# A change to a kernel

A Trainium2 kernel in raw Bass. Each change is traced through the code before it is run; then its result is given, and at the end why.

## The inputs

From the reference program:

~~~python
D_MODEL = 1024
BATCH = 1
SEQ = 512
DEPTH = 2
DEC_BATCH = 1
DEC_SEQ = 64
PAST_LEN = 1024
CHUNK = 64
N_MIXERS = 2
N_A = (DEPTH + 1) // 2
N_B = DEPTH // 2
SGU_CHUNK = 128
D_SGU = 2 * D_MODEL
SGU_GROUP_DIM = 128
SGU_GROUPS = D_SGU // SGU_GROUP_DIM
N_HEADS = 16
Q_LORA = 384
KV_LORA = 256
NOPE_DIM = 64
ROPE_DIM = 32
V_DIM = 64
QK_DIM = NOPE_DIM + ROPE_DIM
ATTN_SCALE = 1.0 / math.sqrt(QK_DIM)
ROPE_BASE = 10000.0
Q_BLOCK = 128
D_FF = 4 * D_MODEL
EPS = 1e-6
NEG_INF = -1e30
kernel_name = 'streaming_sgu_mla_hybrid_step'
_drawn_inputs = setup_inputs
def setup_inputs(seed: int = 0) -> dict:
    key = jax.random.key(seed)
    ks = jax.random.split(key, 24)
    def nrm(k, shape, scale):
        return jax.random.normal(k, shape, jnp.float32) * scale
    def gain(k, shape):
        return 1.0 + 0.1 * jax.random.normal(k, shape, jnp.float32)
    return {
        'x_prompt': nrm(ks[0], (BATCH, SEQ, D_MODEL), 1.0),
        'x_sample': nrm(ks[1], (DEC_BATCH, DEC_SEQ, D_MODEL), 1.0),
        'cache_kv_latent': nrm(ks[2], (N_B, DEC_BATCH, PAST_LEN, KV_LORA), 1.0),
        'cache_k_rope': nrm(ks[3], (N_B, DEC_BATCH, PAST_LEN, ROPE_DIM), 1.0),
        'mix_norm_g': gain(ks[4], (DEPTH, D_MODEL)),
        'mlp_norm_g': gain(ks[5], (DEPTH, D_MODEL)),
        'sgu_w_in': nrm(ks[6], (N_A, D_MODEL, 2 * D_SGU), D_MODEL ** -0.5),
        'sgu_norm_g': gain(ks[7], (N_A, D_SGU)),
        'sgu_w_s': nrm(ks[8], (N_A, SGU_GROUPS, SGU_CHUNK, SGU_CHUNK), 0.5 * SGU_CHUNK ** -0.5),
        'sgu_b_s': gain(ks[9], (N_A, SGU_GROUPS, SGU_CHUNK)),
        'sgu_w_out': nrm(ks[10], (N_A, D_SGU, D_MODEL), D_SGU ** -0.5),
        'mla_w_in': nrm(ks[11], (N_B, D_MODEL, Q_LORA + KV_LORA + ROPE_DIM), D_MODEL ** -0.5),
        'mla_q_norm_g': gain(ks[12], (N_B, Q_LORA)),
        'mla_kv_norm_g': gain(ks[13], (N_B, KV_LORA)),
        'mla_w_uq': nrm(ks[14], (N_B, Q_LORA, N_HEADS * QK_DIM), Q_LORA ** -0.5),
        'mla_w_ukv': nrm(ks[15], (N_B, KV_LORA, N_HEADS * (NOPE_DIM + V_DIM)), KV_LORA ** -0.5),
        'mla_q_nope_g': gain(ks[16], (N_B, NOPE_DIM)),
        'mla_q_rope_g': gain(ks[17], (N_B, ROPE_DIM)),
        'mla_k_nope_g': gain(ks[18], (N_B, NOPE_DIM)),
        'mla_k_rope_g': gain(ks[19], (N_B, ROPE_DIM)),
        'mla_w_o': nrm(ks[20], (N_B, N_HEADS * V_DIM, D_MODEL), (N_HEADS * V_DIM) ** -0.5),
        'mlp_w_up': nrm(ks[21], (DEPTH, D_MODEL, D_FF), D_MODEL ** -0.5),
        'mlp_w_down': nrm(ks[22], (DEPTH, D_FF, D_MODEL), D_FF ** -0.5),
    }
def setup_inputs(seed=0):
    import zlib
    import numpy as np
    out = dict(_drawn_inputs(seed))
    spreads = {}
    factors = {'cache_k_rope': 3.539,
     'mla_q_norm_g': 8.0,
     'mla_q_nope_g': 8.0,
     'mla_q_rope_g': 8.0,
     'mla_k_nope_g': 8.0}
    for name, (base, spread) in spreads.items():
        noise = np.random.default_rng([zlib.crc32(name.encode()), seed]).standard_normal(out[name].shape)
        drawn = base * np.exp(spread * noise) if base else spread * noise
        out[name] = jnp.asarray(drawn.astype(out[name].dtype))
    for name, factor in factors.items():
        out[name] = (out[name] * factor).astype(out[name].dtype)
    return out
~~~

## The kernel

This version passes the check below. Parts that the changes do not touch are left out, as marked.

~~~python
from contextlib import ExitStack
import numpy as np
import concourse.bass as bass
from concourse import mybir
F32 = mybir.dt.float32
F32R = mybir.dt.float32r
ALU = mybir.AluOpType
ACT = mybir.ActivationFunctionType
AX_X = mybir.AxisListType.X
P = 128
D = 1024
KD = D // P
SEQ, DEC, PAST = 512, 64, 1024
T = SEQ + DEC
TH = T // 2
NT = 5
ROWS = [P] * 4 + [DEC]
CHUNK = 64
DS = 2 * D
GROUPS = DS // P
DFF = 4 * D
HEADS, NOPE, ROPE, VD = 16, 64, 32, 64
QK = NOPE + ROPE
QL, KL = 384, 256
KEYS = SEQ + PAST + DEC
KT_N = 13
# ... lines 27 to 32 left out
UNIT = 1024
SLOTS = 4
# ... lines 35 to 44 left out
PAIRS = 4
PRODUCTS = 7
QUARTER = 8 + PAIRS * PRODUCTS
POOL_LOW, DVE_LOW = (1, 2, 3, 5, 6), (0, 4)
Q_LOW = 4 + PAIRS * len(POOL_LOW) + 4
# ... lines 50 to 52 left out
F_SGU, F_MLP0, F_O = 0, 32, 32 + 4 * QUARTER
# ... lines 54 to 60 left out
L_IN = L_MLP0 + 4 * Q_LOW - 4
# ... lines 62 to 66 left out
PIECES, PV = [], []
# ... lines 68 to 79 left out
NO = 4
OUT_AFTER = {("sample", 0, 2): 0, ("prompt", 0, 3): 1, ("sample", 1, 2): 2}
def pv_of(p):
    return next(n for n, (_, _, _, pieces) in enumerate(PV) if p in pieces)
# ... lines 84 to 90 stand in the diff
    owed, outs = [], []
    for p, (item, _) in enumerate(PIECES):
        kind, a, blk = ITEMS[item]
        if p == RING - 1:
            steps += [("fill", first_ahead[-1]), ("score", first_ahead[-1])]
# ... lines 96 to 109 left out
    for v in owed[:-1]:
        steps.append(("pv", v))
        if PV[v][:3] in OUT_AFTER:
            outs.append(OUT_AFTER[PV[v][:3]])
    return steps + [("out", n) for n in outs]
ORDER = attention_order()
# ... lines 116 to 122 stand in the diff
        continue
    if _step[0] == "samples":
        ACT_ORDER += _late
        _late = []
    ACT_ORDER.append(_step)
    if _step[0] == "turn" and _late:
# ... lines 129 to 131 left out
    for step in ORDER:
# ... lines 133 to 140 left out
def build_trunk(nc, xt, gains, stream, ws, bs, sgu_gcol, sgu_grow, cache_ct, cache_krt, lat_g, q_nope_g,
                q_rope_g, k_nope_g, rope_cs, mask_rows, out_x, out_kv, out_kr, out_v):
    with ExitStack() as ctx:
        sem_of = lambda name: ctx.enter_context(nc.semaphore(name))
# ... lines 145 to 151 left out
        def place(name, shape, dt, at):
            return nc.alloc_sbuf_tensor_at(name, shape, dt, offset=at)
# ... lines 154 to 157 left out
        h_hi = place("h_hi", [P, KD, T], F32R, a_at)
        h_lo = place("h_lo", [P, KD, T], F32R, a_at + 4 * KD * T)
# ... lines 160 to 170 left out
        raw = new("raw", [P, SLOTS, UNIT])
        w_hi = new("w_hi", [P, SLOTS, UNIT], F32R)
        w_lo = new("w_lo", [P, SLOTS, UNIT], F32R)
# ... lines 174 to 192 left out
        bump = [r_at]
        def scratch(name, shape, dt=F32):
            at = bump[0]
            bump[0] += (4 * int(np.prod(shape[1:])) + 31) // 32 * 32
            assert bump[0] <= r_at + SCRATCH, name
            return place(name, shape, dt, at)
        rms_bc = scratch("rms_bc", [P, T])
        sq_sum = scratch("sq_sum", [P, T])
        act_t = scratch("act_t", [P, 2, T])
        mixed = scratch("mixed", [P, T])
# ... lines 203 to 208 stand in the diff
        rope_b = scratch("rope_b", [P, NT, HG, ROPE])
        k_sq = scratch("k_sq", [P, 2, HG * NOPE])
        q_sq = scratch("q_sq", [P, 2, HG * QK])
        k_norm = scratch("k_norm", [P, 3, HG, NOPE])
        bump[0] = r_at
        probs = scratch("probs", [P, DEEP, SEQ])
        probs_s = scratch("probs_s", [P, 2, SKEYS])
        turned = scratch("turned", [P, DEEP, SEQ])
        ident = new("ident", [P, P])
# ... lines 218 to 227 left out
        rms_tok = new("rms_tok", [P, NT])
# ... lines 229 to 244 left out
        ps = ctx.enter_context(nc.psum_tensor("ps", [P, 8, 512], F32))
        x_loaded = [sem_of(f"x_loaded{k}") for k in range(KD)]
        gains_loaded = sem_of("gains_loaded")
        const_loaded = sem_of("const_loaded")
        half_loaded = sem_of("half_loaded")
        cache_loaded = sem_of("cache_loaded")
        rows_loaded = sem_of("rows_loaded")
        stored = sem_of("stored")
# ... lines 253 to 258 stand in the diff
        lifted = sem_of("lifted")
        w_sum_set = sem_of("w_sum_set")
        t_set = sem_of("t_set")
        ones_set = sem_of("ones_set")
# ... lines 263 to 267 left out
        h_ready = sem_of("h_ready")
        x_sq = sem_of("x_sq")
        first_sq = sem_of("first_sq")
        first_sq_added = sem_of("first_sq_added")
        sq_added = sem_of("sq_added")
# ... lines 273 to 278 left out
        rms_bc_set = sem_of("rms_bc_set")
        tok_done = sem_of("tok_done")
        tok_read = sem_of("tok_read")
        pair_set = sem_of("pair_set")
# ... lines 283 to 322 left out
        vals_set = sem_of("vals_set")
# ... lines 324 to 341 left out
        out_read = sem_of("out_read")
        ds = bass.ds
        TILE_BANKS = (2, 0)
        STAT = 7
# ... lines 346 to 352 stand in the diff
        def tile_psum(slot):
            b = TILE_BANKS[slot]
# ... lines 355 to 360 stand in the diff
            return w[:, b // 2, (b % 2) * 512:(b % 2) * 512 + 512]
        def factor(i, b):
            top, low = 2 * i % SLOTS, 2 * i % SLOTS + 1
            return (ps[:, S1_BANK, :], raw[:, top, 0:512], raw[:, top, 512:UNIT], w_sum[:, i % 2, :], second_sum(i),
                    raw[:, low, 512:UNIT], raw[:, low, 0:512])[b]
# ... lines 366 to 375 left out
        def key_bank(j):
            return (7, 5, 6, 2)[j % 4]
# ... lines 378 to 403 left out
        def take_piece(eng, copy, p, g, piece_set):
            item, tiles = PIECES[p]
# ... lines 406 to 416 left out
        def _(sp):
            for u in (0, 2):
                for k in (2 * u, 2 * u + 1):
                    sp.dma_start(x[:, k, :], xt[:, k, :]).then_inc(x_loaded[k], 16)
                sp.dma_start(raw[:, u + 1, :], stream[u + 1]).then_inc(raw_loaded[u + 1], 16)
            def plain(first, end, lows):
                for unit in range(first, end):
                    sp.wait_ge(split_lo, unit - first + lows + 1)
                    sp.dma_start(raw[:, unit % SLOTS, :], stream[unit]).then_inc(raw_loaded[unit % SLOTS], 16)
            def quarter(q, unit0, low0, dve_low0, last):
                for j in range(4, 12):
                    sp.wait_ge(split_lo, q * Q_LOW + (low0 - 4 + j - 3))
                    sp.dma_start(raw[:, j % SLOTS, :], stream[q * 16 + (unit0 + j)]).then_inc(raw_loaded[j % SLOTS], 16)
                for j in range(12, 16 if last else 20):
                    i = (j - 12) // 2
                    sp.wait_ge(split_lo, q * Q_LOW + (low0 + 4 + (i + 1) * len(POOL_LOW)))
                    sp.wait_ge(low_set, q * Q_DVE_LOW + (dve_low0 + (i + 1) * len(DVE_LOW)))
                    sp.dma_start(raw[:, j % SLOTS, :], stream[q * 16 + (unit0 + j)]).then_inc(raw_loaded[j % SLOTS], 16)
# ... lines 435 to 441 left out
        def _(pool):
            loads, units = pool.alloc_register("loads"), pool.alloc_register("units")
            nc.gpsimd.memset(ident[:], 0.0).then_inc(ident_zero, 1)
# ... lines 445 to 454 left out
            def split(u, n, i, first=False, done_shift=0, high_shift=0):
                if not first:
                    pool.reg_mov(loads, i * 16 + 16)
                    pool.reg_mov(units, n + (done_shift - SLOTS + 1))
                    pool.wait_ge(ident_zero, 1)
                    pool.wait_ge(unit_done, units)
                pool.wait_ge(raw_loaded[u], 16 if first else loads)
                nc.gpsimd.tensor_scalar(w_hi[:, u, :], raw[:, u, :], 1.0, 0.0, ALU.mult, ALU.add).then_inc(split_hi, 1)
# ... lines 463 to 469 stand in the diff
                for u in range(SLOTS):
                    split(u, i * SLOTS + u, i)
            def low_unit(j, cast):
                u = j % SLOTS
                pool.wait_ge(w_cast, cast)
                nc.gpsimd.tensor_tensor(w_lo[:, u, :], raw[:, u, :], w_hi[:, u, :].bitcast(F32),
                                        ALU.subtract).then_inc(split_lo, 1)
            def quarter(q, cast0, last):
                for j in range(4):
                    low_unit(j, q * Q_CAST + (cast0 + j + 1))
                for i in range(PAIRS):
                    for b in POOL_LOW:
                        pool.wait_ge(w_cast, q * Q_CAST + (cast0 + 4 + PRODUCTS * i + b + 1))
                        nc.gpsimd.tensor_tensor(block_of(w_lo, b), factor(i, b), block_of(w_hi, b).bitcast(F32),
                                                ALU.subtract).then_inc(split_lo, 1)
# ... lines 485 to 492 left out
            def rope_products(tiles, rows):
# ... lines 494 to 499 left out
                nc.gpsimd.tensor_tensor(a, part, table(0, 0, ROPE), ALU.mult).then_inc(q_step, 1)
                nc.gpsimd.tensor_tensor(b[:, :, :, 0:h], part[:, :, :, h:ROPE], table(1, 0, h),
                                        ALU.mult).then_inc(q_step, 1)
                nc.gpsimd.tensor_tensor(b[:, :, :, h:ROPE], part[:, :, :, 0:h], table(1, h, ROPE),
                                        ALU.mult).then_inc(q_step, 1)
            with pool.Fori(0, NG, 1) as g:
                pool.wait_ge(q_read, g * NT + NT)
                pool.wait_ge(rms_q_set, g + 1)
                for t in range(NT):
# ... lines 509 to 511 left out
                    nc.gpsimd.tensor_tensor(q3, q3, w3, ALU.mult).then_inc(q_step, 1)
                pool.wait_ge(q_step, g * 11 + 5)
                for steps, tiles, rows in ((8, slice(0, 4), P), (11, slice(4, 5), DEC)):
                    rope_products(tiles, rows)
                    pool.wait_ge(q_step, g * 11 + steps)
                    nc.gpsimd.tensor_tensor(q_tok[0:rows, tiles, :, NOPE:QK], rope_a[0:rows, tiles],
                                            rope_b[0:rows, tiles], ALU.add).then_inc(q_ready, 1)
                for u in range(SLOTS):
                    split(u, g * SLOTS + (U_GRP + SLOTS + u), g + (U_GRP + SLOTS) // SLOTS, **LATER)
                for i, (_, _, blk) in enumerate(PROMPT):
# ... lines 522 to 527 left out
                    nc.gpsimd.tensor_scalar(row, row, inv_sums[:, at:at + 1], None, ALU.mult).then_inc(scaled, 1)
# ... lines 529 to 535 left out
        def _(pe):
            filled, freed = pe.alloc_register("filled"), pe.alloc_register("freed")
            def three(out, l_hi, l_lo, r_hi, r_lo, first, last):
                nc.tensor.matmul(out, l_hi, r_hi, start=first, stop=False)
                nc.tensor.matmul(out, l_hi, r_lo, start=False, stop=False)
                return nc.tensor.matmul(out, l_lo, r_hi, start=False, stop=last)
            def feature_tile(u, f, n, operand, ready, count, middle=None):
                pe.wait_ge(split_lo, n + 1)
# ... lines 544 to 556 left out
                last.then_inc(unit_done, 1)
            H = (h_hi, h_lo)
            HID = (hid_hi, hid_lo)
            def norm_sums(s):
                if s == 0:
                    pe.wait_ge(first_sq_added, 2 * KD)
                else:
                    pe.wait_ge(sq_added, 9 * s + 1)
                for t in range(NT):
                    last = nc.tensor.matmul(ps[0:ROWS[t], STAT, t:t + 1], sq_sum[:, cols(t)], ones[:, 0:1],
                                            start=True, stop=True)
# ... lines 568 to 576 stand in the diff
                nc.tensor.matmul(out, h_pair[:, k, :], r_hi, start=first, stop=False, skip_group_check=True)
                return nc.tensor.matmul(out[0:DEC], h_hi[:, k, SEQ:T], r_lo, start=False, stop=last,
# ... lines 579 to 591 stand in the diff
                            k = j + 4 * k2 if halves_apart else 2 * j + k2
                            if h_count == 0 and t == 0:
                                pe.wait_ge(h_ready, k + 1)
                            w = slice(k2 * 512, k2 * 512 + width)
                            if pack and t == NT - 1:
                                last = packed(ps[:, bank_of(parity, t), 0:width], k, w_hi[:, j, w], w_lo[:, j, w],
                                              k == 0, k == KD - 1)
                                continue
                            last = three(ps[0:ROWS[t], bank_of(parity, t), 0:width], h_hi[:, k, cols(t)],
                                         h_lo[:, k, cols(t)], w_hi[:, j, w], w_lo[:, j, w], k == 0, k == KD - 1)
                        if j == 3 and t < NT - 1:
                            last.then_inc(tok_done, 1)
                    last.then_inc(unit_done, 1)
                    if between and j in between:
                        between[j]()
            pe.sem_inc(tile_read, 2)
            pe.sem_inc(tok_read, 10)
            pe.sem_inc(mix_read, 4)
# ... lines 610 to 622 stand in the diff
                pe.wait_ge(half_loaded, filled)
                with pe.Fori(0, 2, 1) as i:
                    for u in range(4):
                        f = half * 16 + i * 4 + u
                        g = half * 8 + i * 4 + u
                        m = i * 4 + u
                        feature_tile(u, f, f + U_SGU, H, h_ready, KD)
                        pe.wait_ge(tok_read, 10 + 20)
# ... lines 631 to 644 left out
            def product(i, p, op, bank, opens, ready):
# ... lines 646 to 655 left out
                done.then_inc(unit_done, 1)
            def mlp(f0, l0, dve_l0, b0, h_count, s, spread_n):
                def up(q, j):
                    return j % 4, q * QUARTER + (f0 + j), q * Q_LOW + (l0 - 4 + j)
                def down(q):
                    with pe.Fori(0, 2, 1) as i2:
                        for par in range(2):
# ... lines 663 to 671 left out
                            pe.wait_ge(split_lo, low)
                            product(par, 1, 1, X, True, hid + 1)
                            pe.wait_ge(split_lo, low + 1)
                            product(par, 2, 2, Y, True, hid + 2)
                            pe.wait_ge(split_lo, low + 2)
# ... lines 677 to 681 left out
                            pe.wait_ge(split_lo, low + 3)
                            pe.wait_ge(tile_read, t0 + 2)
                            product(par, 5, 6, Y, True, hid + 3)
                            pe.wait_ge(split_lo, low + 4)
# ... lines 686 to 700 left out
            def turn_latents(pieces):
                for L in pieces:
                    t = L % NT
                    r = ROWS[t]
                    n_k, at = (3, 0) if L < NT else (2, QL)
                    pe.wait_ge(lat_ready, L + 1)
                    if L in (3, 4, 8, 9):
                        pe.wait_ge(lat_split, L - 2)
                    for k in range(n_k):
# ... lines 710 to 716 stand in the diff
            def times_values(n, g):
                kind, a, blk, pieces = PV[n]
                waited = {("prompt", 1, 0): 1, ("prompt", 1, 1): 2}.get((kind, a, blk))
                for p in pieces:
# ... lines 721 to 727 left out
                elif n == 0:
                    pe.reg_mov(freed, g * KT_N + KT_N)
                    pe.wait_ge(ident_set, 1)
                    pe.wait_ge(vals_set, freed)
                for m, kt in enumerate(PIECES[pieces[0]][1]):
                    for hh in range(2):
                        h = 2 * a + hh
                        to = slice(hh * VD, hh * VD + VD)
# ... lines 736 to 747 left out
            def head_group(g, first):
                if first:
                    pe.wait_ge(lat_split, NT)
                for k in range(3):
                    pe.wait_ge(split_lo, g * 4 + (L_GRP + k + 1))
                    for t in range(NT):
                        if first and k == 0 and t == 3:
                            pe.wait_ge(tok_read, 10 + 30)
# ... lines 756 to 761 left out
                    last.then_inc(unit_done, 1)
# ... lines 763 to 782 left out
                for j in range(KT_N):
                    r = key_rows(j)
                    keys = slice(key_at(j), key_at(j) + r)
                    if j >= 4:
                        pe.wait_ge(k_ready, g * KT_N + (j - 3))
# ... lines 788 to 795 left out
                    last.then_inc(kv_done if j < KT_N - 1 else unit_done, 1)
# ... lines 797 to 806 left out
                    for t in turns_behind(j):
# ... lines 808 to 817 left out
                        for h in range(HG):
                            last = nc.tensor.transpose(ps[0:QK, t % 2, h * P:h * P + rq], q_tok[0:rq, t, h, :],
                                                       ident[0:rq, 0:rq])
                        last.then_inc(q_turned, 1)
                def fill(i):
                    (bank,), (before,) = SCORE_PLAN[("score", i)]
# ... lines 824 to 829 stand in the diff
                    if before is None:
                        pe.wait_ge(qT_set, g * NT + NT)
                        if bank == SCORE_BANK + 2:
                            pe.wait_ge(k_ready, g * KT_N + (KT_N - 1))
                    else:
                        pe.wait_ge(probs_set, g * NI + (before[1] + 1))
                    rows = slice(blk * P, (blk + 1) * P)
# ... lines 837 to 841 left out
                def score_samples():
                    pe.wait_ge(kT_set, g * KT_N + KT_N)
# ... lines 844 to 858 left out
                def turn(p):
                    item, tiles = PIECES[p]
# ... lines 861 to 885 left out
                pe.wait_ge(kT_set, g * KT_N + 4)
                for step, n in ORDER:
                    if step == "score":
                        score(n)
                    elif step == "samples":
                        score_samples()
                    elif step == "key":
                        turn_keys(n)
                    elif step == "turn":
                        turn(n)
                    elif step == "pv":
# ... lines 897 to 902 stand in the diff
            def o_parts(ks, last=False):
                for k in ks:
                    for n2 in range(2):
                        tok = slice(n2 * TH, n2 * TH + TH)
                        done = three(tile_psum(0)[:, n2, :], w_hi[:, 0, k * P:(k + 1) * P], w_lo[:, 0, k * P:(k + 1) * P],
                                     hid_hi[:, k, tok], hid_lo[:, k, tok], k == 0, k == KD - 1)
                if last:
                    done.then_inc(unit_done, 1)
            pe.wait_ge(split_lo, L_O + 1)
            pe.wait_ge(tile_read, F_O + 1)
# ... lines 913 to 923 left out
        def _(dve):
            def norm_stats(s):
                dve.wait_ge(stat_summed, s + 1)
                nc.vector.tensor_scalar(var_tok[:, 0:4], ps[:, STAT, 0:4], 1.0 / D, EPS, ALU.mult,
                                        ALU.add).then_inc(var_set, 1)
                nc.vector.tensor_scalar(var_tok[0:DEC, 4:5], ps[0:DEC, STAT, 4:5], 1.0 / D, EPS, ALU.mult,
                                        ALU.add).then_inc(var_set, 1)
# ... lines 931 to 939 left out
            def fold_samples(n, out, bank):
                width = out.shape[1]
                dve.wait_ge(fold_set, n + 1)
                nc.vector.tensor_tensor(out, ps[0:DEC, bank, 0:width], mixed[0:DEC, 0:width], ALU.add).then_inc(folded, 1)
            def clear_sums():
                nc.vector.memset(sq_sum[:], 0.0).then_inc(sq_added, 1)
            def low_part(m, s, nth=None):
                nth = m if nth is None else nth
                dve.wait_ge(h_hi_set, nth + (8 * s + 1))
                xm, hm, lm = x[:, ds(m, 1), :], h_hi[:, ds(m, 1), :], h_lo[:, ds(m, 1), :]
                nc.vector.scalar_tensor_tensor(out=lm, in0=xm, scalar=gains_sb[:, s, ds(m, 1)],
                                               in1=hm.bitcast(F32), op0=ALU.mult,
                                               op1=ALU.subtract).then_inc(h_ready, 1)
            def add_square(m, slot, s, nth=None):
                nth = m if nth is None else nth
# ... lines 955 to 960 stand in the diff
            def add_to_x(u, m, f, n):
                dve.wait_ge(unit_done, n + 1)
                dve.wait_ge(tile_read, f + 2)
                xm = x[:, ds(m, 1), :].rearrange("p o (n c) -> p (o n) c", n=2)
                nc.vector.tensor_tensor(xm, tile_psum(u % 2), xm, ALU.add).then_inc(tile_read, 1)
# ... lines 966 to 970 left out
            for n in range(2 * KD):
# ... lines 972 to 975 left out
                else:
                    dve.wait_ge(sq_added, 1)
                nc.vector.tensor_tensor(half, ps[:, 5 + n % 3, 0:TH], half, ALU.add).then_inc(first_sq_added, 1)
# ... lines 979 to 988 left out
            nc.vector.tensor_scalar(ss_v1[:], ss_v1[:], 1.0 / DS, EPS, ALU.mult, ALU.add).then_inc(rms_v_step, 1)
# ... lines 990 to 992 left out
            dve.wait_ge(rms_bc_set, 2)
            def norm_v(g, slot):
                for tiles, r in ((slice(0, 4), P), (slice(4, 5), DEC)):
                    n = tiles.stop - tiles.start
                    nc.vector.tensor_tensor(vn[0:r, slot, tiles, :], v[0:r, tiles, ds(g * P, P)],
                                            rms_v[0:r, tiles].unsqueeze(2).broadcast_to([r, n, P]),
                                            ALU.mult).then_inc(vn_ready, 1)
            def gate(half):
                dve.wait_ge(half_loaded, half * 48 + 48)
                with dve.Fori(0, 2, 1) as i:
                    for u in range(4):
                        slot = u % 2
# ... lines 1005 to 1049 left out
            def mlp(f0, d0, unit0, l0, dve_l0, cast0, sum0, t0, b0, sq0, s, spread_n, last_s):
# ... lines 1051 to 1084 left out
                def up(q):
                    for j in range(8):
# ... lines 1087 to 1093 left out
                        if not second:
                            nc.vector.tensor_tensor(hb[:, 0, :], hb[:, 2, :], hb[:, 1, :],
                                                    ALU.subtract).then_inc(t_set, 1)
                            low_operand(q, i, 0, slice(0, 2), slice(0, 2))
                        else:
# ... lines 1099 to 1101 left out
                            nc.vector.tensor_tensor(hb[:, 5, :], hb[:, 4, :], hb[:, 0, :],
                                                    ALU.subtract).then_inc(t_set, 1)
                            nc.vector.tensor_tensor(hb[:, 6, :], hb[:, 4, :], hb[:, 2, :],
                                                    ALU.subtract).then_inc(t_set, 1)
                            dve.wait_ge(t_set, at + 2)
                            nc.vector.tensor_tensor(hb[:, 7, :], hb[:, 3, :], hb[:, 5, :],
                                                    ALU.subtract).then_inc(t_set, 1)
# ... lines 1109 to 1120 left out
                def down(q, next_s=None):
                    for i in range(PAIRS):
# ... lines 1123 to 1125 left out
                        def add(p, m, cols, bank):
                            dve.wait_ge(unit_done, p0 + (p + 1))
                            dve.wait_ge(tile_read, e0 + p)
                            nc.vector.tensor_tensor(x[:, m, cols], ps[:, bank, 0:TH], x[:, m, cols],
                                                    ALU.add).then_inc(tile_read, 1)
# ... lines 1131 to 1136 left out
                        first, second = slice(0, TH), slice(TH, T)
                        if next_s is not None and i == 0:
                            clear_sums()
                        add(0, i + 4, second, Z)
                        if i == 0:
                            low_operand(q, PAIRS - 1, 2, slice(4, 7), slice(5, 8))
                        end_sums(2)
                        add(1, i, first, X)
# ... lines 1145 to 1151 stand in the diff
                        add(4, i, second, X)
# ... lines 1153 to 1159 stand in the diff
                        dve.wait_ge(unit_done, p0 + 7)
                        dve.wait_ge(tile_read, e0 + 6)
                        nc.vector.tensor_tensor(halves(x[:, i + 4, :]),
# ... lines 1163 to 1169 stand in the diff
                up(3)
                down(3, last_s)
            mlp(F_MLP0, D_MLP0, U_MLP0, L_MLP0, 0, 0, 0, 0, B_MLP0, 0, 1, 1, 2)
            dve.wait_ge(stored, 16)
            half = ROPE // 2
            nc.vector.memset(krr[:, :, 0:NOPE], 0.0).then_inc(krr_step, 1)
            nc.vector.scalar_tensor_tensor(out=gq_col[0:NOPE, :], in0=gq_col[0:NOPE, :], scalar=SCALE,
                                           in1=gk_col[0:NOPE, :], op0=ALU.mult, op1=ALU.mult).then_inc(gq_step, 1)
            nc.vector.memset(gq_col[NOPE:QK, :], SCALE).then_inc(gq_step, 1)
            nc.vector.tensor_tensor(cs_q[:, 0], cs_sb[:, 0], gq_row[:].unsqueeze(1).broadcast_to([P, NT, ROPE]),
                                    ALU.mult).then_inc(gq_step, 1)
            for lo, other in ((0, half), (half, 0)):
                nc.vector.tensor_tensor(cs_q[:, 1, :, lo:lo + half], cs_sb[:, 1, :, lo:lo + half],
                                        gq_row[:, other:other + half].unsqueeze(1).broadcast_to([P, NT, half]),
                                        ALU.mult).then_inc(gq_step, 1)
            for k in range(2):
                dve.wait_ge(cache_hi, k + 1)
                nc.vector.tensor_tensor(cT_lo[:, k, SEQ:SEQ + PAST], cache_raw[:, k, :],
                                        cT_hi[:, k, SEQ:SEQ + PAST].bitcast(F32),
                                        ALU.subtract).then_inc(cache_split, 1)
            norm_stats(2)
            def norm_latents(which, steps, roots, sums_wanted):
                parts = [(0, QL), (QL, KL), (QL + KL, ROPE)]
                dve.wait_ge(ss_lat_set, sums_wanted)
                for w in which:
                    nc.vector.tensor_scalar(ss_lat[:, w, :], ss_lat[:, w, :], 1.0 / parts[w][1], EPS, ALU.mult,
                                            ALU.add).then_inc(lat_step, 1)
                dve.wait_ge(lat_step, steps + len(which))
# ... lines 1198 to 1200 left out
                for w in which:
                    at, width = parts[w]
                    for t in range(NT):
                        r = ROWS[t]
                        piece = lat[0:r, t, at:at + width]
                        nc.vector.scalar_tensor_tensor(out=piece, in0=piece, scalar=rms_lat[0:r, w, t:t + 1],
                                                       in1=lat_g_bc[0:r, at:at + width], op0=ALU.mult,
                                                       op1=ALU.mult).then_inc(lat_ready, 1)
            def split_latents(pieces):
                for L in pieces:
# ... lines 1211 to 1214 left out
                    nc.vector.tensor_tensor(lo[:, :, at:at + r],
                                            ps[:, latent_bank(L), 0:n_k * P].rearrange(
                                                "p (k c) -> p k c", k=n_k)[:, :, 0:r],
                                            hi[:, :, at:at + r].bitcast(F32), ALU.subtract).then_inc(lat_split, 1)
# ... lines 1219 to 1235 left out
            def low_out(n, g):
                kt = g * 2 + n // 2
                dve.wait_ge(out_hi, g * NO + (n + 1))
                for src, lo, hi in out_part(n):
                    last = nc.vector.tensor_tensor(hid_lo[:, ds(kt, 1), lo:hi], src.unsqueeze(1),
# ... lines 1241 to 1343 left out
        def _(act):
            act.dma_start(gains_sb[:], gains).then_inc(gains_loaded, 16)
            for u in (0, 2):
                act.dma_start(raw[:, u, :], stream[u]).then_inc(raw_loaded[u], 16)
# ... lines 1348 to 1350 left out
            nc.scalar.activation(junk[:, 0:1], ones[:, 0:1], ACT.Square)
            def copy_low_half(bank, width):
                nc.scalar.copy(mixed[0:DEC, 0:width], ps[DEC:2 * DEC, bank, 0:width]).then_inc(fold_set, 1)
            def load_half(half):
                at = slice(8 * half, 8 * half + 8)
                act.dma_start(ws_sb[0:CHUNK, :, :], ws[0:CHUNK, at, :]).then_inc(half_loaded, 16)
                act.dma_start(ws_sb[CHUNK:P, :, CHUNK:P], ws[CHUNK:P, at, CHUNK:P]).then_inc(half_loaded, 16)
                act.dma_start(b_bc[:], bs[at, :].partition_broadcast(P)).then_inc(half_loaded, 16)
# ... lines 1359 to 1376 stand in the diff
                operand(k, 0)
            for n in range(2 * KD):
                if n >= 3:
                    act.wait_ge(first_sq_added, n - 2)
                nc.scalar.activation(ps[:, 5 + n % 3, 0:TH], x[:, n // 2, n % 2 * TH:n % 2 * TH + TH],
                                     ACT.Square).then_inc(first_sq, 1)
            for dst, src in ((sgu_g[:], sgu_gcol),
                             (v_out[:], sgu_grow.partition_broadcast(DEC)),
# ... lines 1385 to 1388 left out
            load_half(0)
            act.wait_ge(h_hi_set, KD)
            nc.scalar.copy(h_pair[:, :, 0:DEC], h_hi[:, :, SEQ:T]).then_inc(pair_set, 1)
# ... lines 1392 to 1403 stand in the diff
                    else:
                        act.wait_ge(unit_done, c * 4 + 4)
                    vc = v[0:r, t, c * 512:(c + 1) * 512]
                    packed = c > 0 and t == NT - 1
                    if packed:
                        copy_low_half(bank_of(parity, t), 512)
# ... lines 1410 to 1416 stand in the diff
            nc.scalar.activation(rms_v[:], ss_v1[:], ACT.Sqrt).then_inc(rms_v_set, 1)
            def gate(half):
                with act.Fori(0, 2, 1) as i:
                    for u in range(4):
# ... lines 1421 to 1423 left out
                        nc.scalar.activation(act_t[:, u % 2, :], act_t[:, u % 2, :], ACT.Gelu).then_inc(u_set, 1)
                        act.wait_ge(y_set, g + 1)
                        nc.scalar.copy(hid_hi[:, ds(m, 1), :], mixed[:].unsqueeze(1)).then_inc(hid_hi_set, 1)
# ... lines 1427 to 1436 left out
            act.dma_start(out_v, v_out[:]).then_inc(stored, 16)
            gate(1)
            operands(1, 24)
            def mlp(f0, d0, unit0, dve_l0, cast0, sum0, t0, b0, sq0, s, spread_n, last_s):
                norm_root(s)
                norm_take(spread_n)
                def cast_unit(q, j):
                    u = j % SLOTS
                    act.wait_ge(raw_loaded[u], q * 64 + loads_of(unit0 + j))
                    nc.scalar.copy(w_hi[:, u, :], raw[:, u, :]).then_inc(w_cast, 1)
                def cast_block(q, i, b):
# ... lines 1448 to 1450 left out
                    else:
                        act.wait_ge(raw_loaded[2 * i % SLOTS + b // 5], q * 64 + loads_of(unit0 + 8 + 2 * i))
                    nc.scalar.copy(block_of(w_hi, b), factor(i, b)).then_inc(w_cast, 1)
                def lift(q, i):
                    slot = 2 * i % SLOTS + 1
                    act.wait_ge(raw_loaded[slot], q * 64 + loads_of(unit0 + 8 + 2 * i))
                    if i:
                        act.wait_ge(low_set, q * Q_DVE_LOW + (dve_l0 + len(DVE_LOW) * (i - 1) + 1))
                    nc.scalar.copy(ps[:, S1_BANK, :], raw[:, slot, 0:512]).then_inc(lifted, 1)
                def cast_operand(i, ops, tmp):
                    nc.scalar.copy(op_hi[:, ops, i, :], hb[:, tmp, :]).then_inc(hid_hi_set, 1)
                def up(q):
                    for j in range(8):
# ... lines 1464 to 1467 left out
                        nc.scalar.activation(part, part, ACT.Square).then_inc(hid_sq, 1)
# ... lines 1469 to 1483 left out
                def down(q, next_s, to_come):
                    for i in range(PAIRS):
                        p0 = q * QUARTER + (d0 + 8 + PRODUCTS * i)
                        e0 = q * QUARTER + (f0 + 8 + PRODUCTS * i + 3)
                        for b in range(PRODUCTS):
                            if i + 1 < PAIRS:
                                act.wait_ge(unit_done, p0 + (b + 1))
                                cast_block(q, i + 1, b)
                                if b == 4 and i + 2 < PAIRS:
                                    lift(q, i + 2)
                            elif b in (1, 3, 5, 6) and to_come:
                                act.wait_ge(unit_done, p0 + (b + 1))
                                cast_unit(q, 16 + b // 2)
                            if next_s is not None and b == 4:
                                act.wait_ge(tile_read, e0 + 4)
# ... lines 1499 to 1505 stand in the diff
                                act.dma_start(out_x[:, m, :], x[:, m, :]).then_inc(stored, 16)
                with act.Fori(0, 3, 1) as q:
                    up(q)
                    down(q, None, True)
                up(3)
                down(3, last_s, last_s is not None)
# ... lines 1512 to 1515 left out
            for k in range(2):
                nc.scalar.copy(cT_hi[:, k, SEQ:SEQ + PAST], cache_raw[:, k, :]).then_inc(cache_hi, 1)
# ... lines 1518 to 1530 left out
            for c in range(2):
                at, width = (0, QL) if c == 0 else (QL, KL + ROPE)
                for t in range(NT):
# ... lines 1534 to 1536 left out
                    else:
                        act.wait_ge(unit_done, D_IN + 4 * c + 4)
                    nc.scalar.activation(lat[0:r, t, at:at + width], ps[0:r, bank_of(c, t), 0:width], ACT.Copy,
                                         scale=rms_tok[0:r, t:t + 1]).then_inc(tok_read, 1)
                    act.wait_ge(tok_read, 30 + 5 * c + t + 1)
# ... lines 1542 to 1551 left out
            act.wait_ge(unit_done, D_GRP)
            act.dma_start(kT[NOPE:QK, :, SEQ:SEQ + PAST],
                          cache_krt.unsqueeze(1).broadcast_to([ROPE, HG, PAST])).then_inc(rows_loaded, 16)
# ... lines 1555 to 1578 left out
            def head_group(g, first):
# ... lines 1580 to 1598 left out
                def take_keys(j):
                    r = key_rows(j)
                    act.wait_ge(k_turned, g * KT_N + (j + 1))
                    for hh in range(2):
                        to = kT[0:NOPE].rearrange("p (a b) n -> p a b n", b=2)[:, :, hh, key_at(j):key_at(j) + r]
# ... lines 1604 to 1699 left out
        both = np.concatenate([kv[:, heads, :NOPE].reshape(KL, -1), kv[:, heads, NOPE:].reshape(KL, -1)], 1)
# ... lines 1701 to 1762 left out
~~~

## The check

Each version is built for the chip and then run in the instruction-level simulator with its race detector on. The run must end, and the outputs must be finite and agree with the reference within bounds. A version can fail by a data race, a semaphore race, a deadlock, NaN or inf, wrong values, a read of memory that it has not written, or a refusal by the build. The simulator fills memory that was never written with NaN and refuses most reads of bytes that still belong to an earlier tile.

## Change 1, to the kernel above

~~~diff
--- before.py
+++ after.py
@@ -84,7 +84,8 @@
 def stat_of(item):
     return item
 def attention_order():
-    steps = [("key", KT_N - 3), ("score", 0), ("score", 1), ("key", KT_N - 2), ("score", 2), ("key", KT_N - 1),
+    steps = [("key", KT_N - 3), ("score", 0), ("score", 1), ("warm", KT_N - 2), ("key", KT_N - 2), ("score", 2), ("key", KT_N - 1),
+             ("warm", KT_N - 1),
              ("samples", 0)]
     first_ahead = [ITEMS.index(PROMPT[i]) for i in range(RING, 2 * RING)]
     steps += [("score", n) for n in first_ahead[:-1]]
@@ -116,7 +117,7 @@
 ACT_ORDER = []
 _late = []
 for _step in ORDER:
-    if _step[0] == "fill":
+    if _step[0] in ("fill", "warm"):
         continue
     if _step[0] == "score":
         _late.append(_step)
@@ -203,6 +204,7 @@
         diag = scratch("diag", [P, NT, P])
         v_out = scratch("v_out", [DEC, DS])
         junk = scratch("junk", [P, 512])
+        late_sq = place("late_sq", [P, 3, T], F32, bump[0] - 4 * 512 - 4 * DS)
         bump[0] = r_at
         q_tok = scratch("q_tok", [P, NT, HG, QK])
         rope_a = scratch("rope_a", [P, NT, HG, ROPE])
@@ -253,6 +255,7 @@
         raw_loaded = [sem_of(f"raw_loaded{i}") for i in range(SLOTS)]
         split_hi = sem_of("split_hi")
         split_lo = sem_of("split_lo")
+        first_half = sem_of("first_half")
         unit_done = sem_of("unit_done")
         w_cast = sem_of("w_cast")
         low_set = sem_of("low_set")
@@ -346,7 +349,8 @@
         SETUPS = 7
         CONSTS = 6
         FILL = 6
-        WARM, WARM_BANK = 16, 2
+        KEY_FILL = (3, 3)
+        WARM, WARM_BANK = 25, 2
         S1_BANK, S2_BANK = 7, 3
         def halves(a):
             return a.rearrange("p (n c) -> p n c", n=2)
@@ -355,6 +359,10 @@
             return ps[:, b:b + 2, 0:TH]
         def cols(t):
             return slice(t * P, t * P + ROWS[t])
+        def spread_banks(n):
+            return (3, 4) if n == 0 else (5, 6)
+        def v_place(t):
+            return t - 3 if t >= 3 else t + 2
         def bank_of(chunk, t):
             return t - 3 if t >= 3 else 2 + 3 * (chunk % 2) + t
         def block_of(w, b):
@@ -463,7 +471,17 @@
                 pool.wait_ge(split_hi, n + (high_shift + 1))
                 nc.gpsimd.tensor_tensor(w_lo[:, u, :], raw[:, u, :], w_hi[:, u, :].bitcast(F32),
                                         ALU.subtract).then_inc(split_lo, 1)
-            for u in range(SLOTS):
+            left, right = slice(0, UNIT // 2), slice(UNIT // 2, UNIT)
+            pool.wait_ge(raw_loaded[0], 16)
+            nc.gpsimd.tensor_scalar(w_hi[:, 0, left], raw[:, 0, left], 1.0, 0.0, ALU.mult, ALU.add).then_inc(first_half, 1)
+            pool.wait_ge(first_half, 1)
+            nc.gpsimd.tensor_tensor(w_lo[:, 0, left], raw[:, 0, left], w_hi[:, 0, left].bitcast(F32),
+                                    ALU.subtract).then_inc(first_half, 1)
+            nc.gpsimd.tensor_scalar(w_hi[:, 0, right], raw[:, 0, right], 1.0, 0.0, ALU.mult, ALU.add).then_inc(split_hi, 1)
+            pool.wait_ge(split_hi, 1)
+            nc.gpsimd.tensor_tensor(w_lo[:, 0, right], raw[:, 0, right], w_hi[:, 0, right].bitcast(F32),
+                                    ALU.subtract).then_inc(split_lo, 1)
+            for u in range(1, SLOTS):
                 split(u, u, 0, first=True)
             LATER = dict(done_shift=D_IN - U_IN, high_shift=-(U_IN - U_MLP0))
             with pool.Fori(1, U_MLP0 // SLOTS + 1, 1) as i:
@@ -568,9 +586,10 @@
                 last.then_inc(stat_summed, 1)
             def norm_spread(n):
                 pe.wait_ge(diag_set, n + 1)
+                a, b = spread_banks(n)
                 for t in range(NT):
                     r = ROWS[t]
-                    out = ps[:, 5, t * P:(t + 1) * P] if t < 4 else ps[:, 6, 0:DEC]
+                    out = ps[:, a, t * P:(t + 1) * P] if t < 4 else ps[:, b, 0:DEC]
                     last = nc.tensor.matmul(out, ones[0:r, :], diag[0:r, t, 0:r], start=True, stop=True)
                 last.then_inc(rms_spread, 1)
             def packed(out, k, r_hi, r_lo, first, last):
@@ -579,13 +598,16 @@
                                         skip_group_check=True)
             def token_chunk(chunk, parity, first_unit, width, between=None, h_count=None, tiles=None,
                             halves_apart=False, pack=False):
-                for j in range(4):
+                for j in range(1 if h_count == 0 else 0, 4):
                     pe.wait_ge(split_lo, first_unit + j + 1)
                     if h_count:
                         pe.wait_ge(h_ready, h_count + 2 * j + 2)
                     for t in range(NT):
                         if j == 0:
-                            pe.wait_ge(tok_read, chunk * 5 + t + (1 if t < 3 else 6))
+                            if chunk < 4:
+                                pe.wait_ge(tok_read, 5 * chunk + v_place(t) + (1 if t < 3 else 6))
+                            else:
+                                pe.wait_ge(tok_read, chunk * 5 + t + (1 if t < 3 else 6))
                             if tiles is not None and t in (0, 3):
                                 pe.wait_ge(tile_read, tiles + (1 if t == 0 else 2))
                         for k2 in range(2):
@@ -610,13 +632,26 @@
             pe.wait_ge(ones_set, 1)
             for _ in range(WARM):
                 nc.tensor.matmul(ps[:, WARM_BANK, 0:P], ones[:], ones[:], start=True, stop=True)
+            pe.wait_ge(first_half, 2)
+            for k in range(2):
+                if k:
+                    pe.wait_ge(split_lo, 1)
+                pe.wait_ge(h_ready, k + 1)
+                w = slice(k * 512, k * 512 + 512)
+                for t in range(NT):
+                    last = three(ps[0:ROWS[t], bank_of(0, t), 0:512], h_hi[:, k, cols(t)], h_lo[:, k, cols(t)],
+                                 w_hi[:, 0, w], w_lo[:, 0, w], k == 0, False)
+            last.then_inc(unit_done, 1)
             token_chunk(0, 0, 0, 512, h_count=0,
-                        between={2: lambda: norm_sums(0), 3: lambda: norm_spread(0)})
+                        between={2: lambda: norm_sums(0)})
             pe.wait_ge(var_set, 2)
+            pe.wait_ge(pair_set, 2)
+            def spread_first():
+                pe.wait_ge(tok_read, 10 + 15)
+                norm_spread(0)
+            for c in range(1, 4):
+                token_chunk(c, c % 2, 4 * c, 512, pack=True, between={2: spread_first} if c == 3 else None)
             pe.wait_ge(rms_bc_set, 2)
-            pe.wait_ge(pair_set, 2)
-            for c in range(1, 4):
-                token_chunk(c, c % 2, 4 * c, 512, pack=True)
             with pe.Fori(0, 2, 1) as half:
                 pe.reg_mov(filled, half * 48 + 48)
                 pe.wait_ge(set_up, SETUPS)
@@ -710,7 +745,7 @@
                         last = nc.tensor.transpose(ps[:, latent_bank(L), k * P:k * P + r],
                                                    lat[0:r, t, at + k * P:at + (k + 1) * P], ident[0:r, 0:r])
                     last.then_inc(lat_turned, 1)
-            token_chunk(4, 0, L_IN, QL, between={1: lambda: norm_sums(2)}, h_count=2 * KD, tiles=F_O, halves_apart=True)
+            token_chunk(4, 0, L_IN, QL, between={2: lambda: norm_sums(2)}, h_count=2 * KD, tiles=F_O, halves_apart=True)
             pe.wait_ge(var_set, 6)
             token_chunk(5, 1, L_IN + 4, KL + ROPE, halves_apart=True,
                         between={1: lambda: turn_latents(range(0, 3)), 2: lambda: turn_latents(range(3, NT))})
@@ -824,6 +859,10 @@
                     pe.wait_ge(probs_set, g * NI + (before[1] + 1))
                     for _ in range(FILL):
                         nc.tensor.matmul(ps[:, bank, 0:P], ident[:], ident[:], start=True, stop=True)
+                def warm(j):
+                    pe.wait_ge(vals_set, g * KT_N + (KT_N - 2))
+                    for _ in range(KEY_FILL[j - (KT_N - 2)]):
+                        nc.tensor.matmul(ps[:, key_bank(KT_N - 4), 0:P], ident[:], ident[:], start=True, stop=True)
                 def score(i):
                     _, a, blk = ITEMS[i]
                     (bank,), (before,) = SCORE_PLAN[("score", i)]
@@ -897,6 +936,8 @@
                         times_values(n, g)
                     elif step == "fill":
                         fill(n)
+                    elif step == "warm":
+                        warm(n)
             head_group(0, True)
             with pe.Fori(1, NG, 1) as g:
                 head_group(g, False)
@@ -955,6 +996,11 @@
                 dve.wait_ge(x_sq, nth + (8 * s - 7))
                 dve.wait_ge(sq_added, nth + (9 * s - 7))
                 nc.vector.tensor_tensor(sq_sum[:], sq_sum[:], act_t[:, slot, :], ALU.add).then_inc(sq_added, 1)
+            def add_last_squares(s):
+                dve.wait_ge(x_sq, 8 * s)
+                for n, sq in enumerate((late_sq[:, 0, :], late_sq[:, 1, :], late_sq[:, 2, :], act_t[:, 1, :])):
+                    dve.wait_ge(sq_added, 9 * s - 7 + PAIRS + n)
+                    nc.vector.tensor_tensor(sq_sum[:], sq_sum[:], sq, ALU.add).then_inc(sq_added, 1)
             def next_operand(m, slot, s, nth=None):
                 low_part(m, s, nth)
                 add_square(m, slot, s, nth)
@@ -1145,7 +1191,7 @@
                         if i + 1 < PAIRS:
                             low_block(q, i + 1, DVE_LOW[0])
                         if next_s is not None and i:
-                            next_operand(i + 3, 1, next_s, 2 * i - 1)
+                            low_part(i + 3, next_s, 2 * i - 1)
                         add(2, i, first, Y)
                         end_sums(3)
                         add(3, i, second, Z)
@@ -1153,7 +1199,10 @@
                         begin_sums(0)
                         add(5, i + 4, first, Y)
                         if next_s is not None:
-                            next_operand(i, 0, next_s, 2 * i)
+                            low_part(i, next_s, 2 * i)
+                            dve.wait_ge(x_sq, 2 * i + (8 * next_s - 7))
+                            dve.wait_ge(sq_added, i + (9 * next_s - 7))
+                            nc.vector.tensor_tensor(sq_sum[:], sq_sum[:], act_t[:, 0, :], ALU.add).then_inc(sq_added, 1)
                         if i + 1 < PAIRS:
                             low_block(q, i + 1, DVE_LOW[1])
                         begin_sums(1)
@@ -1163,7 +1212,8 @@
                                                 ps[:, X, 0:TH].unsqueeze(1).broadcast_to([P, 2, TH]),
                                                 halves(x[:, i + 4, :]), ALU.add).then_inc(tile_read, 1)
                     if next_s is not None:
-                        next_operand(7, 1, next_s, 7)
+                        low_part(7, next_s, 7)
+                        add_last_squares(next_s)
                 with dve.Fori(0, 3, 1) as q:
                     up(q)
                     down(q)
@@ -1359,18 +1409,20 @@
             def operand(m, s):
                 nc.scalar.activation(h_hi[:, ds(m, 1), :], x[:, ds(m, 1), :], ACT.Copy,
                                      scale=gains_sb[:, s, ds(m, 1)]).then_inc(h_hi_set, 1)
-            def square(m, slot):
-                nc.scalar.activation(act_t[:, slot, :].unsqueeze(1), x[:, ds(m, 1), :], ACT.Square).then_inc(x_sq, 1)
-            def operand_and_square(m, slot, s):
+            def square(m, slot, late=None):
+                to = act_t[:, slot, :] if late is None else late_sq[:, late, :]
+                nc.scalar.activation(to.unsqueeze(1), x[:, ds(m, 1), :], ACT.Square).then_inc(x_sq, 1)
+            def operand_and_square(m, slot, s, late=None):
                 operand(m, s)
-                square(m, slot)
+                square(m, slot, late)
             def norm_root(s):
                 act.wait_ge(inv_set, s + 1)
                 nc.scalar.activation(rms_tok[:], inv_tok[:], ACT.Sqrt).then_inc(rms_set, 1)
             def norm_take(n):
                 act.wait_ge(rms_spread, n + 1)
-                nc.scalar.copy(rms_bc[:, 0:SEQ], ps[:, 5, :]).then_inc(rms_bc_set, 1)
-                nc.scalar.copy(rms_bc[:, SEQ:T], ps[:, 6, 0:DEC]).then_inc(rms_bc_set, 1)
+                a, b = spread_banks(n)
+                nc.scalar.copy(rms_bc[:, 0:SEQ], ps[:, a, :]).then_inc(rms_bc_set, 1)
+                nc.scalar.copy(rms_bc[:, SEQ:T], ps[:, b, 0:DEC]).then_inc(rms_bc_set, 1)
             act.wait_ge(gains_loaded, 16)
             for k in range(KD):
                 act.wait_ge(x_loaded[k], 16)
@@ -1392,12 +1444,14 @@
             act.wait_ge(h_ready, KD)
             nc.scalar.copy(h_pair[:, :, DEC:2 * DEC], h_lo[:, :, SEQ:T]).then_inc(pair_set, 1)
             norm_root(0)
-            norm_take(0)
             act.wait_ge(rms_set, 1)
+            nc.scalar.activation(junk[:, 1:2], rms_tok[:, 0:1], ACT.Gelu)
             act.wait_ge(set_up, SETUPS)
             for c in range(4):
                 parity = c % 2
-                for t in range(NT):
+                if c == 3:
+                    norm_take(0)
+                for t in (range(NT) if c == 3 else (3, 4, 0, 1, 2)):
                     r = ROWS[t]
                     if t < NT - 1:
                         act.wait_ge(tok_done, c * 4 + (t + 1))
@@ -1410,7 +1464,7 @@
                         act.wait_ge(folded, c)
                     nc.scalar.activation(vc, vc if packed else ps[0:r, bank_of(parity, t), :], ACT.Gelu,
                                          scale=rms_tok[0:r, t:t + 1]).then_inc(tok_read, 1)
-                    act.wait_ge(tok_read, c * 5 + (10 + t + 1))
+                    act.wait_ge(tok_read, c * 5 + (10 + (t if c == 3 else v_place(t)) + 1))
                     nc.scalar.activation(junk[0:r, :], vc, ACT.Square,
                                          accum_out=ss_v[0:r, t, c:c + 1]).then_inc(ss_v_set, 1)
             act.wait_ge(rms_v_step, 3)
@@ -1499,7 +1553,8 @@
                                 operand_and_square(i, 0, next_s)
                         if next_s is not None:
                             act.wait_ge(tile_read, e0 + 6)
-                            operand_and_square(i + 4, 1, next_s)
+                            act.wait_ge(stored, 16)
+                            operand_and_square(i + 4, 1, next_s, i if i + 1 < PAIRS else None)
                         elif not to_come:
                             act.wait_ge(tile_read, e0 + 6)
                             for m in (i, i + 4):
~~~

### Trace

1. Hunks in order.
   - `attention_order`: two `("warm", j)` steps. `ACT_ORDER` skips them.
   - `late_sq` [P,3,T], placed 4*512+4*DS bytes below the bump. `first_half` semaphore.
   - `KEY_FILL`, `WARM` 25, `spread_banks`, `v_place`.
   - Pool: unit 0 split in halves.
   - PE: `norm_spread` banks, `token_chunk` skipping j=0 for chunk 0, new `tok_read` counts, an explicit first unit, the spread moved into chunk 3, `norm_sums(2)` after j=2, `warm`.
   - DVE: `add_last_squares`, `next_operand` split up.
   - ACT: late squares, `norm_take(0)` at c==3, a Gelu on `junk[:, 1:2]`, tile order (3,4,0,1,2), a `stored` wait.

2. Pool unit 0. The left half of `w_hi` raises `first_half` to 1, Pool waits for 1, and the left half of `w_lo` raises it to 2. The right half raises `split_hi` to 1, is waited for, and `split_lo` becomes 1. `split(1, 1, 0, first=True)` then waits for `split_hi` 2, which is its own increment. The totals remain one per unit. The operands are SBUF only, which is legal for GpSimd.

3. PE first unit. `pe.wait_ge(first_half, 2)` covers columns 0..511 of `w_hi` and `w_lo`; k=1 waits for `split_lo` 1. `h_ready` k+1 covers `h_hi` and `h_lo` of slice k. The old j=0 used k=2*j+k2, so 0 and 1 with the same column slices. Is a PSUM group broken by the k-outer order? `bank_of(0,t)` gives 2,3,4,0,1, a different bank for each t, so each `start` clears only its own bank. The warm matmuls also use bank 2, but from the same engine and earlier, and `start` on k==0 discards them. `unit_done` rises once here and three times in `range(1, 4)`. The skipped `tok_read` waits were 1,2,3,9,10, all met by `pe.sem_inc(tok_read, 10)`. Closed.

4. ACT tile order against PE reuse. For c<3 the read order is 3,4,0,1,2, and `v_place` gives 0,1,2,3,4. A read of (c,t) completes at 10+5c+v_place+1.
   - Chunk 1, t=3, bank 0: waits for 5+0+6=11, the first read of chunk 0. Correct.
   - Chunk 2, t=0, bank 2: waits for 10+2+1=13, the read of (0,0). Correct.
   - Chunk 3, t=0, bank 5: waits for 18, the read of (1,0)=10+5+2+1=18. Chunk 3, t=4: 15+1+6=22; the read of (2,4)=10+10+1+1=22. Correct.
   - Chunk 4 keeps the old counts: t=3 waits for 29, and chunk 3 in `range(NT)` order gives 10+15+3+1=29. Correct.

   ACT's own wait uses the same indices. `tok_done` c*4+4 before t=3 needs only PE's current chunk. Tile 4 needs `unit_done` c*4+4, also the current chunk, so no cycle arises. The next `copy_low_half` into `mixed` follows the `folded` wait. Closed.

5. The moved spread. Chunk 3 (parity 1) occupies 5,6,7,0,1; the spread writes 3 and 4. Chunk 2 tiles 1 and 2 left data there. `pe.wait_ge(tok_read, 10 + 15)` means all fifteen reads of chunks 0..2 have completed, so no reader remains. ACT reaches `norm_take(0)` after issuing those fifteen reads, and they need only PE's chunk 2 and DVE's folds. Is there a deadlock at c==3? ACT waits for `rms_spread` 1, which PE raises after j=2 of chunk 3. That chunk's j=0 waits reach at most 22, already available. DVE's visible `dve.wait_ge(rms_bc_set, 2)` comes after the sums of `ss_v`; the folds' call sites are left out. PE waits for `rms_bc_set` 2 before the feature tiles take bank 3. The statistics bank 7 is still guarded by `var_set` 2 before chunk 1 uses it, and `pair_set` 2 still comes before `pack`.

6. The Gelu preload reads `rms_tok[:, 0:1]` after `rms_set` 1; that column was written by the Sqrt. It writes one column of `junk`, used only as ACT's discard. Closed.

7. `late_sq` space and overlap. v_out is 4*2048=8192 bytes and junk 2048, both multiples of 32, so the offset is the start of v_out. `late_sq` needs 3*576*4=6912 bytes and ends inside v_out. It takes no new space. v_out's last visible reader is the store `act.dma_start(out_v, v_out[:])`, which raises `stored` by 16. The Trainium skill's DMA page says only the full 16 means that the data has landed; `act.wait_ge(stored, 16)` waits for that. The printed `out_x` stores that also raise `stored` are in the other branch (`next_s` None), after this MLP. The later overlay (`q_tok`, `rope_a`) is written only after the latents, which depend on the norm and therefore on these sums. Any aliases among the left-out placements cannot be checked.

8. Square counts for s=2. `sq_added` is 10 after s=1 and 11 after `clear_sums`. In the loop, trip i waits for 11+i: 11,12,13,14, ending at 15. `add_last_squares` waits for 9*2-7+4+n=15,16,17,18 and ends at 19, which is what `norm_sums(2)` waits for (9*2+1). Each accumulation waits for the previous one, so the same-engine read-after-write is covered.
   `x_sq`: the s=2 squares are 9..16. ACT issues m=0,4,1,5,2,6,3,7. Trip i waits for 2i+9, square m=i. The tail waits for 16. Slot 0 contributes m=0..3; late slots 0..2 contribute m=4..6 and `act_t[:, 1]` m=7. All eight are summed once.

9. Write-after-read on slot 0. Can ACT write m=i+1 before DVE reads m=i? ACT's write in trip i+1 follows `tile_read` e0+4 of that trip, raised by a DVE add issued after trip i's square sum. VectorE is strict FIFO, and the next sum's `sq_added` chain is separate. The earlier sum precedes several DVE adds that wait on further semaphores. Slot 1 is now written only for m=7, once. Late slots are written once each. `low_part(i+3, next_s, 2*i-1)` keeps the nth values 1,3,5, then 7, matching ACT's order. Closed.

10. `norm_sums(2)` moved to after j=2. Chunk 4 uses banks 2,3,4,0,1, so bank 7 is not in it. DVE's sums need no PE work after j=2, so the wait is satisfiable. Chunk 5 waits for `var_set` 6 before its tile in bank 7. Closed.

11. `warm`. `key_bank(9)` is (7,5,6,2)[1]=5. Tiles 10,11,12 use 6,2,7, so bank 5's last key tile is 9. The wait for `vals_set` g*13+11 should cover tile 9's values, and `turn_keys(10)` comes before it in `ORDER`. Does another reader hold bank 5, or do the turned keys or a score live there? The score condition `bank == SCORE_BANK + 2` waits for `k_ready` 12, tile 11, whose bank is 2. That agrees with score banks 0,1,2. The banks of `turn_keys` and the producer of `vals_set` are left out. `KEY_FILL[j - 11]` indexes 0 and 1. `ident` was already read by the latent transposes. Nothing consumes bank 5's warm output in the printed lines, and `ACT_ORDER` skips the step.

12. Weighing. Every reconstructible count agrees: `tok_read`, `sq_added`, `x_sq`, `split_lo`, `unit_done`. The riskiest new access is the write of `late_sq` over v_out, closed by `act.wait_ge(stored, 16)`. Next is the spread into banks 3 and 4, closed by the `tok_read` 25 wait. The residual risks are a data race over the unseen users of bank 5 or unseen aliases of v_out's bytes. The forecast is a pass.

Verdict before the run: it passes the check (chance of passing: 77 in 100).

### Result

The version passed the check. It also gave the right result on a Trainium2 chip.

## Why change 1 passed

A near version failed with a data race:

~~~text
PsumBankConflict: PSUM bank conflict (core 0): Activation WRITE(ps) and the earlier PE WRITE(ps) both use PSUM bank 7, partitions 0-31, and nothing orders them: the earlier instruction is PE instruction #25 and engine Activation is only synchronized with PE instructions through #0.
Prior Instruction I-1325 :  PE Matmult out=[dt.float32@ps_set+3584:[[4096, 128], [1, 128]]] in=[dt.float32@ones_95_set:[[128, 128], [1, 128]], dt.float32@ones_95_set:[[128, 128], [1, 128]]] start_tensor_calc=True stop_tensor_calc=True tile_size=(128, 128) tile_position=(0, 0) 
[cut]
~~~

From that version to this one:

~~~diff
--- before.py
+++ after.py
@@ -351,5 +351,5 @@
         FILL = 6
         KEY_FILL = (3, 3)
-        WARM, WARM_BANK = 25, 7
+        WARM, WARM_BANK = 25, 2
         S1_BANK, S2_BANK = 7, 3
         def halves(a):
~~~

The place nearest to breaking is the warm-up at the start of PE's queue, which this change lengthens from 16 to 25 matmuls: `WARM, WARM_BANK = 25, 2`. PE issues them after `pe.wait_ge(ones_set, 1)`, whose producer is left out, with no printed wait on ACT's squares.

Meanwhile ACT writes squares to `ps[:, 5 + n % 3, 0:TH]`. Its `first_sq_added` wait applies only for `n >= 3`, so n = 0, 1, 2 write banks 5, 6 and 7 with no printed wait on PE. Bank 2 is outside that set. The next printed user of bank 2 is PE's first unit, at t = 0, on the same queue and opened by `start` at k == 0.

The near version differs only in `WARM_BANK` 7. Its message names a PE matmul of `ones` by `ones` into bank 7 and an ACT write to bank 7, with ACT synchronized with PE only through #0. The ACT instruction is not named; likely it is the n = 2 Square.

The deciding rule is in the message and in the Trainium skill's PSUM page: two engines on one bank and quadrant must be ordered, and the hardware does not arbitrate. The near version on a chip: not run. This version passed on a chip.

The trace in hindsight. The forecast was right. Step 3 comes closest to the deciding place: it notes that the warm matmuls use bank 2 "from the same engine and earlier", which covers PE against PE. It does not set them against ACT's early squares in banks 5, 6 and 7, of which the one in bank 7 is likely the ACT write in the near version's message; step 12 ranks `late_sq` and the spread as riskiest instead. Step 11 rested on left-out lines for the banks of `turn_keys` and the producer of `vals_set`, and step 7 for aliases of the bytes of `v_out`. The passing run shows no fault from either doubt in the simulator, and the chip result was right.

To carry over. When a kernel lengthens or moves warm-up matmuls at the start of PE's queue whose result is discarded, list every PSUM bank that ACT or DVE may touch before its first wait tied to PE, and check that the warm-up bank is not among them or that a wait orders the two.
